# First expert pair's token dispatch rebuilt as slot-major accumulation plus PE transposes, with the routing tail reordered and the DMA scratch size set explicitly

A Trainium2 kernel in Tile, reviewed for correctness before it was run.

## The reference

~~~python
import jax, jax.numpy as jnp
from jax import lax
import numpy as np
D_MODEL = 1024
BATCH = 1
SEQ = 512
DEPTH = 1
HEAD_DIM = 64
N_ATTN_HEADS = 8
ATTN_WIDTH = N_ATTN_HEADS * HEAD_DIM
N_SGU_GROUPS = 8
SGU_GROUP_DIM = 64
SGU_WIDTH = N_SGU_GROUPS * SGU_GROUP_DIM
MIX_WIDTH = ATTN_WIDTH + SGU_WIDTH
IN_WIDTH = 3 * ATTN_WIDTH + 2 * SGU_WIDTH
DILATION_PATTERNS = ((128, 1), (512, 4), (2048, 16))
SGU_CHUNK = 128
ROPE_THETA = 500000.0
ROT_DIM = HEAD_DIM // 4
N_GROUPS = 4
EXPERTS_PER_GROUP = 8
TOP_K = 2
EXPERT_FF = 256
LN_EPS = 1e-5
NEG_INF = -1e30
DEEPNORM_ALPHA = (2 * DEPTH) ** 0.25
DEEPNORM_BETA = (8 * DEPTH) ** -0.25
kernel_name = "hybrid_dilated_attn_sgu_hmoe_deepnorm"
def layer_norm(x, g, b):
    xf = x.astype(jnp.float32)
    mu = jnp.mean(xf, -1, keepdims=True)
    xc = xf - mu
    var = jnp.mean(xc * xc, -1, keepdims=True)
    return xc * lax.rsqrt(var + LN_EPS) * g.astype(jnp.float32) + b.astype(jnp.float32)
def rope_tables(positions):
    inv = ROPE_THETA ** (-jnp.arange(0, ROT_DIM, 2, dtype=jnp.float32) / ROT_DIM)
    ang = positions.astype(jnp.float32)[..., None] * inv
    return jnp.cos(ang)[:, :, None, :], jnp.sin(ang)[:, :, None, :]
def apply_partial_rope(t, cos, sin):
    half = ROT_DIM // 2
    t1, t2 = t[..., :half], t[..., half:ROT_DIM]
    return jnp.concatenate([t1 * cos - t2 * sin, t2 * cos + t1 * sin, t[..., ROT_DIM:]], -1)
def dilated_window_attention(q, k, v, window, dilation):
    B, S, H, Dh = q.shape
    d = dilation
    L = S // d
    w_sub = window // d
    blk = min(w_sub, L)
    nb = -(-L // blk)
    Lp = nb * blk
    def to_blocks(t):
        t = t.reshape(B, L, d, H, Dh)
        t = jnp.pad(t, ((0, 0), (0, Lp - L), (0, 0), (0, 0), (0, 0)))
        return t.reshape(B, nb, blk, d, H, Dh)
    qb, kb, vb = to_blocks(q), to_blocks(k), to_blocks(v)
    def with_prev(t):
        prev = jnp.pad(t, ((0, 0), (1, 0), (0, 0), (0, 0), (0, 0), (0, 0)))[:, :nb]
        return jnp.concatenate([prev, t], axis=2)
    kk, vv = with_prev(kb), with_prev(vb)
    s = jnp.einsum('bnqrhe,bnkrhe->bnrhqk', qb, kk) * (Dh ** -0.5)
    qi = jnp.arange(blk)[:, None]
    kj = jnp.arange(2 * blk)[None, :]
    dist = qi + blk - kj
    key_pos = jnp.arange(nb)[:, None, None] * blk - blk + kj[None]
    valid = (dist >= 0) & (dist <= w_sub) & (key_pos >= 0)
    valid = valid[None, :, None, None]
    s = jnp.where(valid, s, NEG_INF)
    m = jnp.max(s, -1)
    p = jnp.where(valid, jnp.exp(s - m[..., None]), 0.0)
    l = jnp.sum(p, -1)
    m_t = jnp.moveaxis(m, -1, 2)
    l_t = jnp.moveaxis(l, -1, 2)
    o = jnp.einsum('bnrhqk,bnkrhe->bnqrhe', p, vv) / l_t[..., None]
    o = o.reshape(B, Lp, d, H, Dh)[:, :L].reshape(B, S, H, Dh)
    m_t = m_t.reshape(B, Lp, d, H)[:, :L].reshape(B, S, H)
    l_t = l_t.reshape(B, Lp, d, H)[:, :L].reshape(B, S, H)
    return o, m_t, l_t
def dilated_mixture_attention(q, k, v):
    res = [dilated_window_attention(q, k, v, w, d) for (w, d) in DILATION_PATTERNS]
    m_all = jnp.stack([r[1] for r in res], 0)
    l_all = jnp.stack([r[2] for r in res], 0)
    o_all = jnp.stack([r[0] for r in res], 0)
    wts = l_all * jnp.exp(m_all - jnp.max(m_all, 0, keepdims=True))
    o = jnp.sum(wts[..., None] * o_all, 0) / jnp.sum(wts, 0)[..., None]
    B, S, H, Dh = q.shape
    return o.reshape(B, S, H * Dh)
def spatial_gating(u, vs, ln_g, ln_b, w_spatial, b_spatial):
    B, S, _ = u.shape
    u = jax.nn.gelu(u.astype(jnp.float32), approximate=False)
    vs = layer_norm(jax.nn.gelu(vs.astype(jnp.float32), approximate=False), ln_g, ln_b)
    vc = vs.reshape(B, S // SGU_CHUNK, SGU_CHUNK, N_SGU_GROUPS, SGU_GROUP_DIM)
    causal = jnp.tril(jnp.ones((SGU_CHUNK, SGU_CHUNK), jnp.float32))
    w = w_spatial.astype(jnp.float32) * causal
    z = jnp.einsum('gts,bcsge->bctge', w, vc)
    z = z + b_spatial.astype(jnp.float32).T[None, None, :, :, None]
    return u * z.reshape(B, S, SGU_WIDTH)
def hierarchical_moe(h, w_group, b_group, w_expert, b_expert, w_gate_up, w_down):
    B, S, D = h.shape
    t = h.reshape(B * S, D)
    g_logits = (t @ w_group + b_group).astype(jnp.float32)
    p_group = jax.nn.softmax(g_logits, -1)
    g_onehot = jax.nn.one_hot(jnp.argmax(g_logits, -1), N_GROUPS, dtype=jnp.float32)
    p_sel = jnp.sum(p_group * g_onehot, -1)
    e_logits = (jnp.einsum('td,gde->tge', t, w_expert) + b_expert).astype(jnp.float32)
    e_sel = jnp.einsum('tge,tg->te', e_logits, g_onehot)
    top_vals, top_idx = lax.top_k(e_sel, TOP_K)
    top_w = jax.nn.softmax(top_vals, -1)
    e_gate = jnp.einsum('tk,tke->te', top_w,
                        jax.nn.one_hot(top_idx, EXPERTS_PER_GROUP, dtype=jnp.float32))
    gate = g_onehot[:, :, None] * e_gate[:, None, :] * p_sel[:, None, None]
    y = jnp.zeros((B * S, D), jnp.float32)
    for g in range(N_GROUPS):
        gu = jnp.einsum('td,edf->tef', t, w_gate_up[g]).astype(jnp.float32)
        a, b = gu[..., :EXPERT_FF], gu[..., EXPERT_FF:]
        act = jax.nn.silu(a) * b * gate[:, g, :, None]
        y = y + jnp.einsum('tef,efd->td', act, w_down[g].astype(jnp.float32))
    return y.reshape(B, S, D)
def setup_inputs(seed: int = 0) -> dict:
    key = jax.random.key(seed)
    ks = jax.random.split(key, 18)
    f32 = jnp.float32
    x = jax.random.normal(ks[0], (BATCH, SEQ, D_MODEL), f32)
    positions = (jax.random.randint(ks[1], (BATCH, 1), 0, 4096, dtype=jnp.int32)
                 + jnp.arange(SEQ, dtype=jnp.int32)[None, :])
    col_scale = jnp.concatenate([jnp.ones((2 * ATTN_WIDTH,), f32),
                                 jnp.full((ATTN_WIDTH,), DEEPNORM_BETA, f32),
                                 jnp.ones((2 * SGU_WIDTH,), f32)])
    w_in = jax.random.normal(ks[2], (DEPTH, D_MODEL, IN_WIDTH), f32) * (D_MODEL ** -0.5) * col_scale
    sgu_ln_g = 1.0 + 0.1 * jax.random.normal(ks[3], (DEPTH, SGU_WIDTH), f32)
    sgu_ln_b = 0.02 * jax.random.normal(ks[4], (DEPTH, SGU_WIDTH), f32)
    w_spatial = jax.random.normal(ks[5], (DEPTH, N_SGU_GROUPS, SGU_CHUNK, SGU_CHUNK), f32) * (SGU_CHUNK ** -0.5)
    b_spatial = 1.0 + 0.1 * jax.random.normal(ks[6], (DEPTH, N_SGU_GROUPS, SGU_CHUNK), f32)
    w_out = jax.random.normal(ks[7], (DEPTH, MIX_WIDTH, D_MODEL), f32) * (MIX_WIDTH ** -0.5) * DEEPNORM_BETA
    ln1_g = 1.0 + 0.1 * jax.random.normal(ks[8], (DEPTH, D_MODEL), f32)
    ln1_b = 0.02 * jax.random.normal(ks[9], (DEPTH, D_MODEL), f32)
    w_group = jax.random.normal(ks[10], (DEPTH, D_MODEL, N_GROUPS), f32) * (D_MODEL ** -0.5)
    b_group = 0.01 * jax.random.normal(ks[11], (DEPTH, N_GROUPS), f32)
    w_expert = jax.random.normal(ks[12], (DEPTH, N_GROUPS, D_MODEL, EXPERTS_PER_GROUP), f32) * (D_MODEL ** -0.5)
    b_expert = 0.01 * jax.random.normal(ks[13], (DEPTH, N_GROUPS, EXPERTS_PER_GROUP), f32)
    w_gate_up = jax.random.normal(ks[14], (DEPTH, N_GROUPS, EXPERTS_PER_GROUP, D_MODEL, 2 * EXPERT_FF), f32) * (D_MODEL ** -0.5)
    w_down = jax.random.normal(ks[15], (DEPTH, N_GROUPS, EXPERTS_PER_GROUP, EXPERT_FF, D_MODEL), f32) * (EXPERT_FF ** -0.5) * DEEPNORM_BETA
    ln2_g = 1.0 + 0.1 * jax.random.normal(ks[16], (DEPTH, D_MODEL), f32)
    ln2_b = 0.02 * jax.random.normal(ks[17], (DEPTH, D_MODEL), f32)
    return {"x": x, "positions": positions, "w_in": w_in, "sgu_ln_g": sgu_ln_g,
            "sgu_ln_b": sgu_ln_b, "w_spatial": w_spatial, "b_spatial": b_spatial,
            "w_out": w_out, "ln1_g": ln1_g, "ln1_b": ln1_b, "w_group": w_group,
            "b_group": b_group, "w_expert": w_expert, "b_expert": b_expert,
            "w_gate_up": w_gate_up, "w_down": w_down, "ln2_g": ln2_g, "ln2_b": ln2_b}
def reference(x, positions, w_in, sgu_ln_g, sgu_ln_b, w_spatial, b_spatial, w_out,
              ln1_g, ln1_b, w_group, b_group, w_expert, b_expert, w_gate_up, w_down,
              ln2_g, ln2_b):
    B, S, _ = x.shape
    cos, sin = rope_tables(positions)
    h = x.astype(jnp.float32)
    for layer in range(DEPTH):
        proj = h @ w_in[layer]
        a0 = ATTN_WIDTH
        q = proj[..., 0:a0].reshape(B, S, N_ATTN_HEADS, HEAD_DIM).astype(jnp.float32)
        k = proj[..., a0:2 * a0].reshape(B, S, N_ATTN_HEADS, HEAD_DIM).astype(jnp.float32)
        v = proj[..., 2 * a0:3 * a0].reshape(B, S, N_ATTN_HEADS, HEAD_DIM).astype(jnp.float32)
        u = proj[..., 3 * a0:3 * a0 + SGU_WIDTH]
        vs = proj[..., 3 * a0 + SGU_WIDTH:]
        q = apply_partial_rope(q, cos, sin)
        k = apply_partial_rope(k, cos, sin)
        attn_out = dilated_mixture_attention(q, k, v)
        sgu_out = spatial_gating(u, vs, sgu_ln_g[layer], sgu_ln_b[layer],
                                 w_spatial[layer], b_spatial[layer])
        mix = jnp.concatenate([attn_out, sgu_out], -1) @ w_out[layer].astype(jnp.float32)
        h = layer_norm(DEEPNORM_ALPHA * h + mix, ln1_g[layer], ln1_b[layer])
        moe = hierarchical_moe(h, w_group[layer], b_group[layer], w_expert[layer],
                               b_expert[layer], w_gate_up[layer], w_down[layer])
        h = layer_norm(DEEPNORM_ALPHA * h + moe, ln2_g[layer], ln2_b[layer])
    return h.astype(x.dtype)
_drawn_inputs = setup_inputs
def setup_inputs(seed=0):
    import zlib
    import numpy as np
    out = dict(_drawn_inputs(seed))
    spreads = {}
    factors = {'sgu_ln_g': 2.899, 'sgu_ln_b': 8.0, 'b_group': 22.491, 'b_expert': 8.0, 'ln2_b': 2.896}
    for name, (base, spread) in spreads.items():
        noise = np.random.default_rng([zlib.crc32(name.encode()), seed]).standard_normal(out[name].shape)
        drawn = base * np.exp(spread * noise) if base else spread * noise
        out[name] = __import__('jax').numpy.asarray(drawn.astype(out[name].dtype))
    for name, factor in factors.items():
        out[name] = (out[name] * factor).astype(out[name].dtype)
    return out
~~~

## The kernel before

This version passed the check below.

Parts that the change does not touch are left out, as marked.

~~~python
import math
from contextlib import ExitStack
import numpy as np
import concourse.bass as bass
import concourse.tile as tile
from concourse import mybir
from concourse.masks import make_identity
F32 = mybir.dt.float32
F32R = mybir.dt.float32r
BF16 = mybir.dt.bfloat16
I32 = mybir.dt.int32
U32 = mybir.dt.uint32
AF = mybir.ActivationFunctionType
ALU = mybir.AluOpType
AX = mybir.AxisListType
PSUM = bass.MemoryType.PSUM
DRAM = bass.MemoryType.DRAM
S = 512
D = 1024
H = 8
HD = 64
NT = 4
KD = 8
NE = 32
CAP = 64
NPAIR = NE // 2
FF = 256
ALPHA = 2.0 ** 0.25
EPS = 1e-5
THETA = 500000.0
ROT = 16
BIG = 1.0e30
def row_bc(ap, n, parts=128):
    return bass.AP(tensor=ap.tensor, offset=ap.offset, ap=[[0, parts], [1, n]])
def rsqrt_dve(nc, pool, y, var, n, name):
    v = pool.tile([128, n], F32, name=name + "_v")
    s = pool.tile([128, n], F32, name=name + "_s")
# ... lines 38 to 44 left out
def layer(tc, I, out):
# ... lines 46 to 54 left out
    def open_pool(name, side="left", space=None):
# ... lines 56 to 61 left out
        p = es.enter_context(tc.tile_pool(**kw))
# ... lines 63 to 77 left out
    def ps_acc():
        return ps_pj.tile([128, 512], F32, name="acc", bufs=4)
    def ps_t():
        return ps_tp.tile([128, 4, 128], F32, name="tp", bufs=2)
    def ps_s():
        return ps_sc.tile([128, 512], F32, name="sc", bufs=2)
    def bc(t, shape):
        return t.to_broadcast(shape)
    h_dram = dram.tile([S, D], F32, name="h_dram")
    x_sb = const.tile([128, NT, D], F32, name="x_sb")
    ident = const.tile([128, 128], F32, name="ident")
    mT = [mixp.tile([128, 2, KD, 128], F32R, name=f"mT{i}") for i in range(NT)]
    BLK = [0, 512, 2048, 1536, 1024]
    raws = {}
    def load_w(b, k, n=2):
        raw = pj.tile([128, 2, 512], F32, name="w_raw", bufs=4)
# ... lines 94 to 111 left out
    xTh = pj.tile([128, KD, S], F32R, name="xTh")
    xTl = pj.tile([128, KD, S], F32R, name="xTl")
# ... lines 114 to 124 left out
    cos2 = sgp.tile([128, NT, 2, 8], F32, name="cos2")
    sin2 = sgp.tile([128, NT, 2, 8], F32, name="sin2")
    MAG = 1.5 * 2.0 ** 23
    def rope_tables():
        pos_i = sgp.tile([4, 128], I32, name="pos_i")
        pool_e.dma_start(out=pos_i, in_=I["positions"].rearrange("a (i p) -> (a i) p", p=128))
        pos_f = sgp.tile([4, 128], F32, name="pos_f")
# ... lines 132 to 134 left out
        pos = sgp.tile([128, NT], F32, name="pos")
        dve.tensor_copy(pos, tp[:, 0, 0:4])
        inv = np.float32(THETA) ** (-np.arange(0, ROT, 2, dtype=np.float32) / np.float32(ROT))
        invt = sgp.tile([128, 8], F32, name="invt")
        for j in range(8):
            pool_e.memset(invt[:, j:j + 1], float(inv[j]))
        def tl(name, *shape):
            return sgp.tile([128, *shape], F32, name=name)
        ang, nrd, nhi, nlo, red = (tl(n, NT, 8) for n in ("ang", "nrd", "nhi", "nlo", "red"))
        dve.tensor_tensor(ang, bc(pos[:, :, None], [128, NT, 8]), bc(invt[:, None, :], [128, NT, 8]), op=ALU.mult)
        TWO_PI = 2.0 * math.pi
# ... lines 146 to 166 left out
        PI_LO = float(np.nextafter(np.float32(math.pi), np.float32(0)))
# ... lines 168 to 178 left out
    abias = seq.tile([128, 4, 128], F32, name="abias")
    def attention_bias():
        def tl(name):
            return sgp.tile([128, 128], F32, name=name)
# ... lines 183 to 203 left out
    sg_g = sgp.tile([128, 512], F32, name="sg_g")
    sg_b = sgp.tile([128, 512], F32, name="sg_b")
    wsT = sgp.tile([128, 8, 128], F32, name="wsT")
    bsp = sgp.tile([128, 8], F32, name="bsp")
    bsp8 = sgp.tile([8, 128], F32, name="bsp8")
    ws = sgp.tile([128, 8, 128], F32, name="ws")
# ... lines 210 to 225 left out
    kh = seq.tile([128, 2, 4, S], F32R, name="kh")
    kl = seq.tile([128, 4, S], F32R, name="kl")
    half = [slice(0, 64), slice(64, 128)]
    v_sb = seq.tile([128, NT, 512], F32, name="v_sb")
    vs_sb = sgp.tile([128, NT, 512], F32, name="vs_sb")
    u_sb = sgp.tile([128, NT, 512], F32, name="u_sb")
# ... lines 232 to 234 left out
    def proj_block(b, evac, first=None):
        acc = [ps_acc() for _ in range(NT)]
        ws_ = {}
        def w(k):
            if k not in ws_:
# ... lines 240 to 242 left out
                wh = pj.tile([128, 512], F32R, name="w_hi", bufs=6)
                wl = pj.tile([128, 512], F32R, name="w_lo", bufs=6)
# ... lines 245 to 278 left out
    def rope_evac(parts, nb):
        def f(i, acc):
            t = pj.tile([128, H, HD], F32, name="qk_nat", bufs=4)
# ... lines 282 to 284 left out
            a = pj.tile([128, H, 2, 8], F32, name="rope_a", bufs=2)
            b = pj.tile([128, H, 2, 8], F32, name="rope_b", bufs=2)
# ... lines 287 to 290 left out
            def tr():
                tp = ps_t()
                for j in range(4):
                    pe.transpose(out=tp[:, j], in_=tf[:, j * 128:(j + 1) * 128], identity=ident)
                parts(i, tp)
            at(nb, 3 + i, tr)
        return f
    mv = sgp.tile([128, NT, 2], F32, name="mv")
    def vs_evac(i, acc):
        act.activation(vs_sb[:, i], acc, AF.Gelu)
        st = sgp.tile([128, 6], F32, name="st", bufs=2)
        dve.bn_stats(st, vs_sb[:, i])
        dve.bn_aggr(mv[:, i], st)
    def sgu_norm():
        rs = sgp.tile([128, NT], F32, name="rs")
        var4 = sgp.tile([128, NT], F32, name="var4")
# ... lines 307 to 311 left out
    def sgu_z(gg):
        zp = ps_tp.tile([128, 2, NT, 64], F32, name="tp", bufs=2)
        for z in range(2):
            g = gg * 2 + z
            pe.matmul(zp[:, z], wsT[:, g], vs_sb[:, :, g * 64:(g + 1) * 64], start=True, stop=True)
        for z in range(2):
            g = gg * 2 + z
            us = u_sb[:, :, g * 64:(g + 1) * 64]
            dve.scalar_tensor_tensor(us, zp[:, z], bsp[:, g:g + 1], us, op0=ALU.add, op1=ALU.mult)
    def sgu_tr(i):
        tp = ps_t()
        for j in range(4):
            pe.transpose(out=tp[:, j], in_=u_sb[:, i, j * 128:(j + 1) * 128], identity=ident)
        hi = mT[i][:, 0, 4:8]
        act.activation(hi, tp, AF.Copy)
        dve.tensor_tensor(mT[i][:, 1, 4:8], tp, hi.bitcast(F32), op=ALU.subtract)
    PTs, outs = {}, {}
    def softmax(h, i, sc):
        hp, par = h // 2, h % 2
        n = 128 * (i + 1)
        q = qs[par][i][:, hp]
        pe.matmul(sc[:, 0:n], q, kh[:, par, hp, 0:n], start=True, stop=False)
        pe.matmul(sc[:, 0:n], q[half[par]], kl[half[par], hp, 0:n], start=False, stop=True)
        st4 = seq.tile([128, 4], F32, name="st4", bufs=8)
        P = (seq if i < NT - 1 else late_p[0]).tile([128, n], F32, name=f"P{i}", bufs=2)
# ... lines 337 to 343 left out
    LOOK = 5
    EARLY = 5
    Ps = {}
    def start_unit(z):
        if z < len(units):
            Ps[z] = softmax(*units[z], ps_s())
    def first_half(w, mm):
        seg = tc.manual_schedule(engines={mybir.EngineType.DVE, mybir.EngineType.Activation})
        seg.__enter__()
        w(0)
        wt = ps_t()
        for z in range(6):
            pe.transpose(out=wt[:, z % 4], in_=ident, identity=ident)
        x_transpose(0, 0)
        for z in range(4):
            pe.transpose(out=wt[:, z % 4], in_=ident, identity=ident)
        x_split(0, 0)
        nxt = [(i, kk) for kk in range(2) for i in range(NT)][1:]
        for i in range(NT):
            mm(i, 0)
            if i == 0:
# ... lines 365 to 369 left out
                x_split(*nxt.pop(0))
            else:
                x_transpose(*nxt[0])
                mm(i, 1)
# ... lines 374 to 391 left out
    sgu_norm()
    proj_block(3, lambda i, acc: act.activation(u_sb[:, i], acc, AF.Gelu))
    for gg in range(4):
        at(4, 3 + gg // 2, sgu_z, gg)
    at(4, 5, sgu_tr, 0)
    at(4, 6, sgu_tr, 1)
    act.preload_act_table(AF.Exp)
    for z in range(EARLY):
        at(4, (3, 3, 5, 7, 7)[z], start_unit, z)
    proj_block(4, lambda i, acc: (act.copy if i % 2 else dve.tensor_copy)(v_sb[:, i], acc))
    sgu_tr(2)
    sgu_tr(3)
    close_pool("pj")
    close_pool("sgp")
    NSLOT = 20
    slots = [None] * NSLOT
    wq = []
    def wslots(a, b, side):
        p = open_pool(f"w{a}", side=side)
        for z in range(a, b):
            slots[z] = lambda z=z: p.tile([128, 2048], F32, name=f"wc{z}")
        return p
    def wslots_in(p, z, tag):
        slots[z] = lambda: p.tile([128, 2048], F32, name=f"wc{z}", tag=tag)
    w0 = wslots(0, 6, "right")
    wo_raw = w0.tile([128, 4, 512], F32, name="wo_raw")
    wslots_in(w0, 11, "wo_raw")
    ln1_g = w0.tile([128, D], F32, name="ln1_g")
    for i, z in enumerate((12, 13, 15, 18)):
        wslots_in(mixp, z, f"mT{i}")
    def wfill(n):
        for src in srcs[len(wq):n]:
            t = slots[len(wq) % NSLOT]()
            if isinstance(t, list):
                for z in range(2):
                    sp.dma_start(out=t[z], in_=src[:, z * D:z * D + D])
            else:
                sp.dma_start(out=t, in_=src)
                t = [t[:, z * D:z * D + D] for z in range(2)]
# ... lines 431 to 437 left out
    KORD = [4, 5, 6, 7, 0, 1, 2, 3]
    wo = [opA.tile([128, 4, 512], F32R, name=f"wo{z}") for z in range(4)]
# ... lines 440 to 444 left out
    def wo_split(n, k):
        z = KORD.index(k)
        wh, wl = woh[n, k], wol[n, k] = wo[z // 2][:, z % 2 * 2], wo[z // 2][:, z % 2 * 2 + 1]
        act.activation(wh, wo_raw[:, k % 4], AF.Copy)
        e = dve if n or z in (2, 6) else pool_e
        e.tensor_tensor(wl, wo_raw[:, k % 4], wh.bitcast(F32), op=ALU.subtract)
    wo_seq = [(n, k) for n in range(2) for k in KORD]
# ... lines 452 to 460 left out
    wfill(6)
    def op_mm(acc, n, i, k):
        wh, wl = woh[n, k], wol[n, k]
        first, last = k == KORD[0], k == KORD[-1]
        mh, ml = mT[i][:, 0, k], mT[i][:, 1, k]
        pe.matmul(acc, mh, wh, start=first, stop=False)
        pe.matmul(acc, mh, wl, start=False, stop=False)
        pe.matmul(acc, ml, wh, start=False, stop=last)
    ep = open_pool("ep", side="right")
    wr = ep.tile([128, KD, 40], F32, name="wr")
# ... lines 471 to 478 left out
    def pv_pair(hp):
        outs[hp] = ps_s() if hp == 2 else ps_acc()
        for j in range(NT):
            for par in range(2):
                h = 2 * hp + par
                a = 16 - 4 * j if par else 5 * j
                pe.matmul(outs[hp][half[par], j * 128:512], v_sb[:, j, h * 64:(h + 1) * 64],
                          PTs[hp][:, a:a + 4 - j].rearrange("p a b -> p (a b)"), start=(j == 0), stop=(j == NT - 1))
# ... lines 487 to 490 left out
    def finish_unit(z):
        h, i = units[z]
        hp, par = h // 2, h % 2
        if hp not in PTs:
            PTs[hp] = aw.tile([128, 20, 128], F32, name="PT", bufs=2)
        tp = ps_t()
        P = Ps.pop(z)
        for j in range(i + 1):
            pe.transpose(out=tp[:, i - j if par else j], in_=P[:, j * 128:(j + 1) * 128], identity=ident)
        a, d = (16 - 4 * i, 5) if par else (i, 4)
        (act.copy if z % 2 else dve.tensor_copy)(PTs[hp][:, a:a + d * i + 1:d], tp[:, 0:i + 1])
    for z in range(EARLY, LOOK):
        start_unit(z)
    accs = {}
    op_done = set()
    def op_first(i, kk):
        if i not in accs:
            accs[i] = ps_acc() if i < 2 else ps_s()
        op_mm(accs[i], 0, i, KORD[kk])
        op_done.add((i, kk))
    fills = [(i, kk) for i in range(NT) for kk in range(4)]
    FZ = (6, 7, 9, 11, 13, 18, 20, 23, 28, 29, 31, 31)
    WZ = (1, 3, 5, 8, 14, 18, 27, 29)
    for z in range(len(units)):
# ... lines 515 to 520 left out
        if z == 12:
            early_loads()
        if z % 8 == 2 and z > 8:
            pv_pair(z // 8 - 1)
    pv_pair(3)
# ... lines 526 to 529 left out
    keep_p = open_pool("keep")
    w7 = wslots(6, 11, "left")
    ln1_b = w7.tile([128, D], F32, name="ln1_b")
    slots[19] = lambda: [p.tile([128, D], F32, name=f"wc19{n[-1]}", tag=n) for p, n in ((w0, "ln1_g"), (w7, "ln1_b"))]
    op = open_pool("op")
    early = op.tile([128, 784], F32, name="early", tag="S0")
    wrb = early[:, 0:320].rearrange("p (k a) -> p k a", k=KD)
    gb8 = early[0:8, 320:576].rearrange("p (z k) -> p z k", z=2)
    onesf, wsum = early[:, 576:704], early[:, 704:784]
    gbT = op.tile([128, 2, 8], F32, name="gbT")
    lg = op.tile([128, NT, 40], F32, name="lg")
    lb = op.tile([128, 40], F32, name="lb")
    eps = op.tile([128, 1], F32, name="eps")
    pool_e.memset(eps, EPS)
    csum = op.tile([128, 40], F32, name="csum")
# ... lines 545 to 551 left out
    def router_weights():
        tp = ps_t()
        for z in range(2):
            pe.transpose(out=tp[:, z, 0:8], in_=gb8[:, z], identity=ident[0:8, 0:8])
        dve.tensor_copy(gbT, tp[:, 0:2, 0:8])
        pool_e.tensor_tensor(wrb, wr, bc(gbT[:, 1, :, None], [128, KD, 40]), op=ALU.mult)
        pool_e.tensor_tensor(wr, wr, bc(gbT[:, 0, :, None], [128, KD, 40]), op=ALU.mult)
    def router_sums():
        cp = ps_s()
        pe.matmul(cp[:, 0:80], onesf, wsum, start=True, stop=True)
        dve.tensor_copy(csum, cp[:, 0:40])
        dve.tensor_tensor(lb, lb, cp[:, 40:80], op=ALU.add)
    st1 = op.tile([128, NT, 2, 6], F32, name="st1")
    rTs, lps = {}, {}
    def resid(i, n, acc):
        xs = x_sb[:, i, n * 512:(n + 1) * 512]
        dve.scalar_tensor_tensor(xs, xs, ALPHA, acc, op0=ALU.mult, op1=ALU.add)
        dve.bn_stats(st1[:, i, n], xs)
    def r_transpose(i, n):
        rTs[i, n] = op.tile([128, 4, 128], F32, name="rT", bufs=2)
        tp = ps_t()
        for j in range(4):
            k = n * 4 + j
            pe.transpose(out=tp[:, j], in_=x_sb[:, i, k * 128:(k + 1) * 128], identity=ident)
        act.copy(rTs[i, n], tp)
    def logit_mm(i, n):
        if n == 0:
            lps[i] = ps_s()
        for k in range(n * 4, n * 4 + 4):
            pe.matmul(lps[i][:, 0:40], rTs[i, n][:, k % 4], wr[:, k], start=(k == 0), stop=(k == KD - 1))
    mv1s = {}
    def ln1_stats(i):
        mv1 = op.tile([128, 6], F32, name="mv1", bufs=4)
# ... lines 585 to 589 left out
        dve.tensor_tensor(mv1[:, 5:6], mv1[:, 4:5], mv1[:, 3:4], op=ALU.mult)
    def ln1_apply(i, cut):
        mv1 = mv1s[i]
        cs = [slice(a, b) for a, b in ((cut, 512), (max(cut, 512), D)) if a < b]
        for c in cs:
            xs = x_sb[:, i, c]
            act.activation(xs, xs, AF.Identity, bias=mv1[:, 5:6], scale=mv1[:, 3:4])
        for c in cs:
            xs = x_sb[:, i, c]
            pool_e.tensor_tensor(xs, xs, ln1_g[:, c], op=ALU.mult)
            pool_e.tensor_tensor(xs, xs, ln1_b[:, c], op=ALU.add)
    def ln1_rest(i, cut, part=None):
        mv1 = mv1s[i]
        xs = x_sb[:, i, 0:cut]
        if part in (None, 0):
            dve.scalar_tensor_tensor(xs, xs, mv1[:, 0:1], ln1_g[:, 0:cut], op0=ALU.subtract, op1=ALU.mult)
        if part in (None, 1):
            dve.scalar_tensor_tensor(xs, xs, mv1[:, 3:4], ln1_b[:, 0:cut], op0=ALU.mult, op1=ALU.add)
    def h_out(i):
        sp.dma_start(out=h_dram[i * 128:(i + 1) * 128, :], in_=x_sb[:, i])
    def logit_out(i):
        mv1 = mv1s[i]
        dve.scalar_tensor_tensor(lg[:, i], csum, mv1[:, 4:5], lps[i][:, 0:40], op0=ALU.mult, op1=ALU.add)
        dve.scalar_tensor_tensor(lg[:, i], lg[:, i], mv1[:, 3:4], lb, op0=ALU.mult, op1=ALU.add)
    def iota(name, shape, pattern, base=0, cm=0, dt=F32, keep=False):
        t = (keep_p if keep else op).tile(shape, dt, name=name)
        pool_e.iota(t, pattern=pattern, base=base, channel_multiplier=cm, allow_small_or_imprecise_dtypes=True)
        return t
    iota_t = iota("iota_t", [128, 128], [[1, 128]], base=-(1 << 20), keep=True)
    iota_v = iota("iota_v", [128, 2, CAP], [[1024, 2], [1, CAP]], keep=True)
    iota_n = iota("iota_n", [128, NE], [[1, NE]], keep=True)
    iota_g = iota("iota_g", [128, 4, 8], [[1, 4], [0, 8]])
    iota_c = iota("iota_c", [128, NE], [[1024, NE]], base=CAP)
    iota_8 = iota("iota_8", [128, NE], [[8, NE]], dt=BF16)
    iota_p = iota("iota_p", [128, NPAIR], [[-2048, NPAIR]])
    ones = op.tile([128, 128], BF16, name="ones")
    tri = op.tile([128, 128], BF16, name="tri")
    pool_e.memset(ones, 1.0)
    pool_e.affine_select(out=tri, in_=ones, pattern=[[1, 128]], compare_op=ALU.is_gt, fill=0.0, base=0, channel_multiplier=-1)
    vals = keep_p.tile([128, NT, 2, 6], BF16, name="vals")
    pool_e.iota(vals[:, :, :, 0], pattern=[[0, 8]], base=0, channel_multiplier=1, allow_small_or_imprecise_dtypes=True)
    pool_e.iota(vals[:, :, :, 1], pattern=[[128, 4], [0, 2]], base=0, channel_multiplier=0, allow_small_or_imprecise_dtypes=True)
    pool_e.memset(vals[:, :, :, 2], -float(1 << 20))
    def small(name, *shape, dt=F32, keep=False):
        return (keep_p if keep else op).tile([128, *shape], dt, name=name)
# ... lines 635 to 637 left out
    ei = small("ei", NT, 8, dt=U32)
    emask = small("emask", NT, NE, keep=True)
    A = small("A", NT, 2, NE, dt=BF16)
    Ab = small("Ab", NT, NE, dt=BF16)
# ... lines 642 to 646 left out
    slot = small("slot", NT, 2)
    slotp = small("slotp", NPAIR, NT, 2, keep=True)
    rks = {}
    def route_pick(a, b):
# ... lines 651 to 665 left out
        dve.tensor_tensor(Ab[:, a:b], A[:, a:b, 0], A[:, a:b, 1], op=ALU.add)
    def route_rank(a, b):
        if not rks:
            rks[0] = ps_s()[:, 0:NT * NE].rearrange("p (i e) -> p i e", i=NT)
        for i in range(a, b):
            for j in range(i + 1):
                pe.matmul(rks[0][:, i], tri if j == i else ones, Ab[:, j], start=(j == 0), stop=False)
            pe.matmul(rks[0][:, i], ones, iota_8, start=False, stop=True)
    def route_gates(a, b):
        n = b - a
        dve.tensor_tensor(ex5[:, a:b, 0:4], lg[:, a:b, 0:4], bc(g8[:, a:b, 0:1], [128, n, 4]), op=ALU.subtract)
# ... lines 677 to 687 left out
        dve.tensor_copy(vals[:, a:b, :, 5], gres[:, a:b])
    def route_slots(i):
        dve.tensor_tensor(t2, A[:, i], bc(rks[0][:, i, None, :], [128, 2, NE]), op=ALU.mult)
        dve.tensor_reduce(slot[:, i], t2, axis=AX.X, op=ALU.add)
        dve.tensor_tensor(slotp[:, :, i], bc(slot[:, i, None, :], [128, NPAIR, 2]), bc(iota_p[:, :, None], [128, NPAIR, 2]),
                          op=ALU.add)
    def route_spill():
        Ag = op.tile([128, NT, 2, NE], F32, name="Ag", tag="S0")
# ... lines 696 to 698 left out
        dve.tensor_tensor(emask, emask, Ag[:, :, 0], op=ALU.mult)
        ct = ps_s()
        for i in range(NT):
            pe.matmul(ct[:, 0:NE], ones, Ab[:, i], start=(i == 0), stop=(i == NT - 1))
        cmax = small("cmax", 1)
        dve.tensor_reduce(cmax, ct[:, 0:NE], axis=AX.X, op=ALU.max)
        cmax_i = small("cmax_i", 1, dt=I32, keep=True)
        dve.tensor_copy(cmax_i, cmax)
        return cmax_i
    sels, tgs, tis = {}, {}, {}
    def pair_sel(p, a, b):
        if p >= NPAIR:
            return
        if p not in sels:
            sels[p] = (op.tile([128, 8, 128], BF16, name=f"sel{p}") if p < 3 else
                       keep_p.tile([128, 8, 128], BF16, name="sel", bufs=1))
        n = 2 * (b - a)
        dve.tensor_tensor(sels[p][:, 2 * a:2 * b], bc(iota_v.rearrange("p a b -> p (a b)")[:, None, :], [128, n, 128]),
                          bc(slotp[:, p, a:b].rearrange("p i z -> p (i z)")[:, :, None], [128, n, 128]), op=ALU.is_equal)
    def pair_list(p, ip, a, b):
        for z in range(8):
            pe.matmul(ip[:, a:b], sels[p][:, z], vals[:, z // 2, z % 2, a:b], start=(z == 0), stop=(z == 7))
    def pair_tok(p, ip, n):
        tgs[p] = keep_p.tile([128, 2], F32, name="tg", bufs=5)
        tis[p] = keep_p.tile([128, 1], I32, name="ti", bufs=5)
        dve.tensor_reduce(tgs[p][:, 0:n], ip[:, 0:3 * n].rearrange("p (a b) -> p a b", a=n), axis=AX.X, op=ALU.add)
        if p <= 2:
            dve.tensor_scalar(tis[p], tgs[p][:, 0:1], float(1 << 20), float(S - 1), op0=ALU.add, op1=ALU.min)
        else:
            dve.tensor_scalar(tis[p], tgs[p][:, 0:1], float(1 << 20), None, op0=ALU.add)
    def gather(p):
        pool_e.indirect_dma_start(out=xgs[p % 2], out_offset=None, in_=h_dram[:, :],
                                  in_offset=bass.IndirectOffsetOnAxis(ap=tis[p][:, 0:1], axis=0),
                                  bounds_check=S - 1, oob_is_err=False)
    def gate_up(p, xT, k, gp):
        for z in range(2):
            zs = slice(64 * z, 64 * z + 64)
            w = wq[6 * p + 2 * (k // 4) + z]
            pe.matmul(gp[zs], xT[k // 4][:, k % 4, zs], w[k % 4 // 2][:, k % 2 * 512:k % 2 * 512 + 512],
                      start=(k == 0), stop=(k == KD - 1))
    S0 = []
    def slots_of(i):
        pair_sel(0, i, i + 1)
        if not S0:
            t = op.tile([128, NT, 128], F32, name="S0")
            S0.extend(t[:, j] for j in range(NT))
        dve.tensor_tensor(S0[i], sels[0][:, 2 * i], sels[0][:, 2 * i + 1], op=ALU.add)
    def spread(acc, k, tiles, start=True, stop=True):
        for i in tiles:
            pe.matmul(acc[:, k % 4 * 128:k % 4 * 128 + 128], x_sb[:, i].rearrange("s (q k) -> s k q", k=KD)[:, k], S0[i],
                      start=(start and i == tiles[0]), stop=(stop and i == tiles[-1]))
    for kk, k in enumerate(KORD):
        if kk == 4:
            seg.__exit__(None, None, None)
            seg = tc.manual_schedule(engines={mybir.EngineType.DVE, mybir.EngineType.Activation, mybir.EngineType.Pool, mybir.EngineType.SP})
            seg.__enter__()
        for i in range(NT):
            if (i, kk) not in op_done:
                op_mm(accs[i], 0, i, k)
        if kk == 5:
            router_weights()
        if kk > 2:
            wo_next()
        wfill({0: 7, 4: 8, 6: 9, 7: 10}.get(kk, 0))
    resid(0, 0, accs[0])
    for i in range(1, NT):
# ... lines 765 to 770 left out
    L = NT - 1
    acc1 = {}
    def op_second(i, kk):
        if i not in acc1:
            acc1[i] = ps_acc()
        if (1, i, kk) not in op_done:
            op_mm(acc1[i], 1, i, KORD[kk])
            op_done.add((1, i, kk))
    for i in range(NT):
        for kk in range(KD):
            if i == L - 1 and kk == 4:
                for z in range(2):
                    op_second(L, z)
                wfill(15)
            op_second(i, kk)
            if i == 1 and kk == 0:
                router_sums()
            if i > 0 and kk == (1 if i < L else 2):
                r_transpose(i - 1, 1)
            if i > 0 and kk == (3 if i < L else 4):
                logit_mm(i - 1, 1)
                logit_out(i - 1)
                route_pick(i - 1, i)
                ln1_apply(i - 1, 512 if i < L else 0)
                if i < L:
                    ln1_rest(i - 1, 512)
            if i == L and kk == 3:
                wfill(17)
            if i == L and kk == 6:
                wfill(18)
            if kk == 5:
                r_transpose(i, 0)
            if kk == 7:
                logit_mm(i, 0)
                if i > 0:
                    route_rank(i - 1, i)
        resid(i, 1, acc1[i])
        if i < L:
            ln1_stats(i)
        if i > 0:
            route_slots(i - 1)
            slots_of(i - 1)
            if i < L:
                h_out(i - 1)
                for p in (1, 2):
                    pair_sel(p, i - 1, i)
        if i < L:
            wfill((13, 14, 16)[i])
    xg12 = opA.tile([128, 2, D], F32, name="xg12", tag="wo3")
    xgs = [xg12[:, p] for p in range(2)]
    h_out(L - 1)
    wfill(19)
    r_transpose(L, 1)
    ln1_stats(L)
    xT0 = [op.tile([128, 4, 128], F32, name="rT", bufs=2) for _ in range(2)]
    x0f = [t.rearrange("p k s -> p (k s)") for t in xT0]
    parts = [ps_acc() for _ in range(4)]
    def part(ks):
        for k in ks:
            spread(parts[k // 4], k, range(L))
    ln1_apply(L, 256)
    act.preload_act_table(AF.Exp)
    for k in (0, 4):
        spread(parts[k // 4], k, [0, 1], stop=False)
    logit_mm(L, 1)
    logit_out(L)
    route_pick(L, NT)
    for k in (0, 4):
        spread(parts[k // 4], k, [2], start=False)
    part([1, 2, 3])
    act.copy(x0f[0], parts[0])
    ln1_rest(L, 256)
    h_out(L)
    route_rank(L, NT)
    route_slots(L)
    slots_of(L)
    part([5, 6, 7])
    act.copy(x0f[1], parts[1])
    for k in range(4):
        spread(parts[2], k, [L])
    for p in (1, 2):
        pair_sel(p, L - 1, NT)
    ip0 = ps_t().rearrange("p a b -> p (a b)")
    ips = [ip0[:, 8 * p:8 * p + 6] for p in range(3)]
    for p in (1, 2, 0):
        pair_list(p, ips[p], 0, 3)
    for k in range(4, KD):
        spread(parts[3], k, [L])
    dve.tensor_tensor(emask, rks[0], bc(iota_c[:, None, :], [128, NT, NE]), op=ALU.is_ge)
    for kk in range(2):
        dve.tensor_tensor(x0f[kk], x0f[kk], parts[2 + kk], op=ALU.add)
        pair_tok(kk + 1, ips[kk + 1], 1)
        gather(kk + 1)
    pair_tok(0, ips[0], 1)
    route_gates(0, NT)
    act.preload_act_table(AF.Silu)
    gp = ps_acc()
    for k in range(KD):
        gate_up(0, xT0, k, gp)
        if k == 0:
            pair_sel(3, 0, NT)
        if k == 5:
            cmax_i = route_spill()
        if k == 6:
            for p in range(3):
                pair_list(p, ips[p], 3, 6)
            for p in range(3):
                dve.tensor_reduce(tgs[p][:, 1:2], ips[p][:, 3:6], axis=AX.X, op=ALU.add)
    gspill = emask
    close_pool("op")
    close_pool("ep")
    mo = open_pool("mo")
    wk = open_pool("wk")
    ybuf = wk.tile([128, 2, D], F32R, name="ybuf")
    xTm = wk.tile([128, 2, 4, 128], F32, name="xTm")
    def one_hot(p, tg):
        G = wk.tile([128, S], F32R, name="G", bufs=2)
        for i in range(NT):
            pool_e.tensor_scalar(G[:, i * 128:i * 128 + 128], iota_t, 128.0 * i, tg[:, 0:1], op0=ALU.add, op1=ALU.is_equal)
        return G
    def transposed(xg, between=()):
        xv = xg.rearrange("s (q k) -> s k q", k=KD)
        for kk in range(2):
            tp = ps_t()
            for j in range(4):
                pe.transpose(out=tp[:, j], in_=xv[:, kk * 4 + j], identity=ident)
            (act.copy if kk else dve.tensor_copy)(xTm[:, kk], tp)
            for c in between:
                combine(*c)
            between = ()
        return [xTm[:, kk] for kk in range(2)]
    def gated(gp, gates):
        sa = mo.tile([128, FF], F32, name="sa", bufs=1)
        act.activation(sa, gp[:, 0:FF], AF.Silu)
        dve.scalar_tensor_tensor(sa, sa, gates, gp[:, FF:], op0=ALU.mult, op1=ALU.mult)
        return sa
    def act_transposed(sa):
        av = sa.rearrange("s (q c) -> s c q", c=2)
        tp = ps_acc().rearrange("p (c s) -> p c s", c=4)
        for c in range(2):
            pe.transpose(out=tp[:, c], in_=av[:, c], identity=ident)
        aT = mo.tile([128, 2, 128], F32, name="aT", bufs=1)
        act.copy(aT, tp[:, 0:2])
        return aT
    def down(p, aT):
        dp = [ps_acc() for _ in range(2)]
        for n in range(2):
            for c in range(2):
# ... lines 919 to 923 left out
        for n in range(2):
# ... lines 925 to 927 left out
            dve.tensor_tensor(yl, dp[n], yh.bitcast(F32), op=ALU.subtract)
    def combine(p, G, i, n, acc=None, wide=False):
        cb = ps_acc() if wide or (acc is not None and i % 2 == 0) else ps_s()
        g = G[:, i * 128:(i + 1) * 128]
        ns = slice(n * 512, n * 512 + 512)
        pe.matmul(cb, g, ybuf[:, 0, ns], start=True, stop=False)
        pe.matmul(cb, g, ybuf[:, 1, ns], start=False, stop=True)
        ys = x_sb[:, i, ns]
        if acc is None:
            dve.tensor_tensor(ys, ys, cb, op=ALU.add)
        else:
            dve.scalar_tensor_tensor(ys, ys, 1.0, cb, op0=ALU.mult, op1=ALU.add, accum_out=acc)
    def fetch(p):
        if p < NPAIR:
            ip = ps_acc()
            pair_list(p, ip, 0, 6)
            pair_tok(p, ip, 2)
            gather(p)
    xTs = {}
    left = []
    AT_K = [0, 0, 0, 0, 0, 5, 5, 5, 5]
    LAST_K = [0, 0, 2, 4, 6, 6, 6, 6, 6]
    for p in range(NPAIR):
        if not p:
            G = one_hot(p, tgs[p])
            left = []
        else:
            gp = ps_acc()
            xT = xTs.pop(p)
            for k in range(KD):
                gate_up(p, xT, k, gp)
                if k == 0:
                    G = one_hot(p, tgs[p])
                    pair_sel(p + 3, 0, NT)
                at_k = AT_K if p + 1 < NPAIR else LAST_K
                for z in range(at_k[k], at_k[k + 1]):
                    combine(*left[z], wide=p + 1 < NPAIR and z in (1, 3, 4))
        wfill(6 * p + 4 + NSLOT)
        sa = gated(gp, tgs[p][:, 1:2])
        if p + 1 < NPAIR:
            xTs[p + 1] = transposed(xgs[(p + 1) % 2], left[5:6])
        fetch(p + 3)
        aT = act_transposed(sa)
        for c in left[6:]:
            combine(*c, wide=c is left[7])
        down(p, aT)
        wfill(6 * p + 6 + NSLOT)
        left = [(p, G, i, n) for i in range(NT) for n in range(2)]
    ln2 = slots[6]().rearrange("p (a d) -> p a d", a=2)
    ln2_g, ln2_b = ln2[:, 0], ln2[:, 1]
    pool_e.dma_start(out=ln2_g, in_=row_bc(I["ln2_g"], D))
    pool_e.dma_start(out=ln2_b, in_=row_bc(I["ln2_b"], D))
    o2 = [slots[z]().rearrange("p (a d) -> p a d", a=2) for z in (7, 8)]
    o_sb = [o2[i // 2][:, i % 2] for i in range(NT)]
    eps2 = mo.tile([128, 1], F32, name="eps2")
    pool_e.memset(eps2, EPS / ALPHA ** 2)
    act.preload_act_table(AF.Sqrt)
    st2 = mo.tile([128, NT, 8], F32, name="st2")
    def ln2_stats(i):
        t = st2[:, i]
        dve.tensor_scalar(t[:, 2:3], t[:, 0:1], t[:, 1:2], -1.0 / D, op0=ALU.add, op1=ALU.mult)
        act.activation(o_sb[i], x_sb[:, i], AF.Square, bias=t[:, 2:3], accum_out=t[:, 3:4])
        act.activation(t[:, 4:5], t[:, 3:4], AF.Sqrt, bias=eps2, scale=1.0 / D)
    def ln2_rstd(i):
# ... lines 992 to 994 left out
    def ln2_high(i, cut):
        t = st2[:, i]
        o = o_sb[i][:, cut:]
        act.activation(o, x_sb[:, i, cut:], AF.Identity, bias=t[:, 6:7], scale=t[:, 5:6])
        pool_e.tensor_tensor(o, o, ln2_g[:, cut:], op=ALU.mult)
        pool_e.tensor_tensor(o, o, ln2_b[:, cut:], op=ALU.add)
    def ln2_low(i, cut):
        t = st2[:, i]
        for c in (slice(0, 512), slice(512, cut)) if cut > 512 else (slice(0, cut),):
            o = o_sb[i][:, c]
            dve.scalar_tensor_tensor(o, x_sb[:, i, c], t[:, 2:3], ln2_g[:, c], op0=ALU.add, op1=ALU.mult)
            dve.scalar_tensor_tensor(o, o, t[:, 5:6], ln2_b[:, c], op0=ALU.mult, op1=ALU.add)
            sp.dma_start(out=out_d[:, i, c], in_=o)
# ... lines 1008 to 1010 left out
    for i in range(NT):
        for n in range(2):
            combine(NPAIR - 1, G, i, n, acc=st2[:, i, n:n + 1])
        if i > 1:
            ln2_rstd(i - 2)
# ... lines 1016 to 1031 left out
    full = nc.values_load(cmax_i[0:1, 0:1], min_val=0, max_val=S)
    ctr = small("ctr", 1, keep=True)
    pool_e.memset(ctr, 0.0)
    order.__exit__(None, None, None)
    with tc.If(full > CAP):
        with tc.For_i(0, NE, 1) as e:
            def wload(z, src):
                t = slots[z]()
                sp.dma_start(out=t, in_=src.rearrange("a p f -> p (a f)"))
                return t
            og = [wload(c, wgu_d[bass.ds(e, 1), :, c * 2048:(c + 1) * 2048]) for c in range(2)]
            od = wload(2, wd_d[bass.ds(e, 1)])
            em = mo.tile([128, NE], F32, name="em")
            dve.tensor_scalar(em, iota_n, ctr, None, op0=ALU.is_equal)
            eg = mo.tile([128, NT, NE], F32, name="eg", tag="aT")
            dve.tensor_tensor(eg, gspill, bc(em[:, None, :], [128, NT, NE]), op=ALU.mult)
            og_t = mo.tile([128, NT], F32, name="og_t")
            dve.tensor_reduce(og_t, eg, axis=AX.X, op=ALU.add)
            dve.tensor_scalar(ctr, ctr, 1.0, None, op0=ALU.add)
            for i in range(NT):
                ho = xgs[i % 2]
                sp.dma_start(out=ho, in_=h_dram[i * 128:(i + 1) * 128, :])
                xT = transposed(ho)
                gp = ps_acc()
                for k in range(KD):
                    pe.matmul(gp, xT[k // 4][:, k % 4], og[k // 4][:, (k % 4) * 512:(k % 4) * 512 + 512],
                              start=(k == 0), stop=(k == KD - 1))
                aT = act_transposed(gated(gp, og_t[:, i:i + 1]))
                dp = [ps_acc() for _ in range(2)]
                for n in range(2):
                    for c in range(2):
                        pe.matmul(dp[n], aT[:, c], od[:, c * 1024 + n * 512:c * 1024 + n * 512 + 512],
                                  start=(c == 0), stop=(c == 1))
                for n in range(2):
                    ys = x_sb[:, i, n * 512:(n + 1) * 512]
                    dve.tensor_tensor(ys, ys, dp[n], op=ALU.add)
        for i in range(NT):
            for n in range(2):
                dve.tensor_reduce(st2[:, i, n:n + 1], x_sb[:, i, n * 512:n * 512 + 512], axis=AX.X, op=ALU.add)
            ln2_stats(i)
            ln2_rstd(i)
            ln2_low(i, D)
    for n in list(stacks)[::-1]:
        close_pool(n)
_INS = ["x", "positions", "w_in", "sgu_ln_g", "sgu_ln_b", "w_spatial", "b_spatial", "w_out", "ln1_g", "ln1_b",
        "w_group", "b_group", "w_expert", "b_expert", "w_gate_up", "w_down", "ln2_g", "ln2_b"]
def kernel(**inputs):
    import concourse.bacc as _bacc
    from concourse.bass_utils import run_bass_kernel_spmd as _run
    nc = _bacc.Bacc("TRN2", target_bir_lowering=False, num_devices=1)
    arrays, I = {}, {}
    for name in _INS:
        a = np.ascontiguousarray(inputs[name])
        arrays[f"in_{name}"] = a
        I[name] = nc.dram_tensor(f"in_{name}", a.shape, mybir.dt.from_np(a.dtype), kind="ExternalInput").ap()
    o = nc.dram_tensor("out_h", (1, S, D), F32, kind="ExternalOutput").ap()
    with tile.TileContext(nc) as tc:
        layer(tc, I, o)
    r = _run(nc, [arrays], core_ids=[0])
    return r.results[0]["out_h"]
~~~

## The change

The first expert pair gets its tokens from SBUF by a one-hot matmul. The change makes the one-hot matrix the stationary operand and streams 512 columns of `x_sb` per matmul, so four token tiles accumulate into two PSUM banks. The result is copied to `xg0` and transposed on the PE into `xT0`. The rank, slot and selection steps move later to suit the new order, and list building for pairs 0 to 2 is placed inside the first gate/up loop. A smaller DMA scratch makes room for `xg0`.

~~~diff
--- before.py
+++ after.py
@@ -742,12 +742,21 @@
         if not S0:
             t = op.tile([128, NT, 128], F32, name="S0")
             S0.extend(t[:, j] for j in range(NT))
         dve.tensor_tensor(S0[i], sels[0][:, 2 * i], sels[0][:, 2 * i + 1], op=ALU.add)
-    def spread(acc, k, tiles, start=True, stop=True):
-        for i in tiles:
-            pe.matmul(acc[:, k % 4 * 128:k % 4 * 128 + 128], x_sb[:, i].rearrange("s (q k) -> s k q", k=KD)[:, k], S0[i],
-                      start=(start and i == tiles[0]), stop=(stop and i == tiles[-1]))
+    xa = []
+    def spread(i):
+        if not xa:
+            xa.extend(ps_acc() for _ in range(2))
+        for n in range(2):
+            pe.matmul(xa[n], S0[i], x_sb[:, i, n * 512:n * 512 + 512], start=(i == 0), stop=(i == NT - 1))
+    def transposed(xg, xT):
+        xv = xg.rearrange("s (q k) -> s k q", k=KD)
+        for kk in range(2):
+            tp = ps_t()
+            for j in range(4):
+                pe.transpose(out=tp[:, j], in_=xv[:, kk * 4 + j], identity=ident)
+            (act.copy if kk else dve.tensor_copy)(xT[kk], tp)
     for kk, k in enumerate(KORD):
         if kk == 4:
             seg.__exit__(None, None, None)
             seg = tc.manual_schedule(engines={mybir.EngineType.DVE, mybir.EngineType.Activation, mybir.EngineType.Pool, mybir.EngineType.SP})
@@ -801,74 +810,70 @@
             if kk == 5:
                 r_transpose(i, 0)
             if kk == 7:
                 logit_mm(i, 0)
-                if i > 0:
+                if 0 < i < L:
                     route_rank(i - 1, i)
         resid(i, 1, acc1[i])
         if i < L:
             ln1_stats(i)
-        if i > 0:
-            route_slots(i - 1)
-            slots_of(i - 1)
-            if i < L:
-                h_out(i - 1)
-                for p in (1, 2):
-                    pair_sel(p, i - 1, i)
+        if i == 1:
+            route_slots(0)
+            slots_of(0)
+        if 0 < i < L:
+            h_out(i - 1)
+        if i == 1:
+            for p in (1, 2):
+                pair_sel(p, 0, 1)
         if i < L:
             wfill((13, 14, 16)[i])
     xg12 = opA.tile([128, 2, D], F32, name="xg12", tag="wo3")
     xgs = [xg12[:, p] for p in range(2)]
     h_out(L - 1)
     wfill(19)
+    spread(0)
     r_transpose(L, 1)
+    route_rank(L - 1, L)
     ln1_stats(L)
-    xT0 = [op.tile([128, 4, 128], F32, name="rT", bufs=2) for _ in range(2)]
-    x0f = [t.rearrange("p k s -> p (k s)") for t in xT0]
-    parts = [ps_acc() for _ in range(4)]
-    def part(ks):
-        for k in ks:
-            spread(parts[k // 4], k, range(L))
-    ln1_apply(L, 256)
+    route_slots(1)
+    slots_of(1)
+    ln1_apply(L, 0)
     act.preload_act_table(AF.Exp)
-    for k in (0, 4):
-        spread(parts[k // 4], k, [0, 1], stop=False)
     logit_mm(L, 1)
     logit_out(L)
+    spread(1)
     route_pick(L, NT)
-    for k in (0, 4):
-        spread(parts[k // 4], k, [2], start=False)
-    part([1, 2, 3])
-    act.copy(x0f[0], parts[0])
-    ln1_rest(L, 256)
     h_out(L)
     route_rank(L, NT)
+    route_slots(2)
+    slots_of(2)
+    spread(2)
     route_slots(L)
     slots_of(L)
-    part([5, 6, 7])
-    act.copy(x0f[1], parts[1])
-    for k in range(4):
-        spread(parts[2], k, [L])
+    spread(L)
+    xg0 = op.tile([128, D], F32, name="xg0")
+    act.copy(xg0[:, 0:512], xa[0])
+    dve.tensor_copy(xg0[:, 512:D], xa[1])
+    xT0 = [op.tile([128, 4, 128], F32, name="rT", bufs=2) for _ in range(2)]
+    transposed(xg0, xT0)
     for p in (1, 2):
-        pair_sel(p, L - 1, NT)
-    ip0 = ps_t().rearrange("p a b -> p (a b)")
+        pair_sel(p, 1, NT)
+    ip0 = ps_s()
     ips = [ip0[:, 8 * p:8 * p + 6] for p in range(3)]
-    for p in (1, 2, 0):
-        pair_list(p, ips[p], 0, 3)
-    for k in range(4, KD):
-        spread(parts[3], k, [L])
     dve.tensor_tensor(emask, rks[0], bc(iota_c[:, None, :], [128, NT, NE]), op=ALU.is_ge)
-    for kk in range(2):
-        dve.tensor_tensor(x0f[kk], x0f[kk], parts[2 + kk], op=ALU.add)
-        pair_tok(kk + 1, ips[kk + 1], 1)
-        gather(kk + 1)
-    pair_tok(0, ips[0], 1)
-    route_gates(0, NT)
-    act.preload_act_table(AF.Silu)
     gp = ps_acc()
     for k in range(KD):
         gate_up(0, xT0, k, gp)
-        if k == 0:
+        if k == 2:
+            for p in (1, 2, 0):
+                pair_list(p, ips[p], 0, 3)
+            for p in (1, 2):
+                pair_tok(p, ips[p], 1)
+                gather(p)
+            pair_tok(0, ips[0], 1)
+            route_gates(0, NT)
+            act.preload_act_table(AF.Silu)
+        if k == 4:
             pair_sel(3, 0, NT)
         if k == 5:
             cmax_i = route_spill()
         if k == 6:
@@ -887,9 +892,9 @@
         G = wk.tile([128, S], F32R, name="G", bufs=2)
         for i in range(NT):
             pool_e.tensor_scalar(G[:, i * 128:i * 128 + 128], iota_t, 128.0 * i, tg[:, 0:1], op0=ALU.add, op1=ALU.is_equal)
         return G
-    def transposed(xg, between=()):
+    def next_transposed(xg, between=()):
         xv = xg.rearrange("s (q k) -> s k q", k=KD)
         for kk in range(2):
             tp = ps_t()
             for j in range(4):
@@ -964,9 +969,9 @@
                     combine(*left[z], wide=p + 1 < NPAIR and z in (1, 3, 4))
         wfill(6 * p + 4 + NSLOT)
         sa = gated(gp, tgs[p][:, 1:2])
         if p + 1 < NPAIR:
-            xTs[p + 1] = transposed(xgs[(p + 1) % 2], left[5:6])
+            xTs[p + 1] = next_transposed(xgs[(p + 1) % 2], left[5:6])
         fetch(p + 3)
         aT = act_transposed(sa)
         for c in left[6:]:
             combine(*c, wide=c is left[7])
@@ -1050,9 +1055,9 @@
             dve.tensor_scalar(ctr, ctr, 1.0, None, op0=ALU.add)
             for i in range(NT):
                 ho = xgs[i % 2]
                 sp.dma_start(out=ho, in_=h_dram[i * 128:(i + 1) * 128, :])
-                xT = transposed(ho)
+                xT = next_transposed(ho)
                 gp = ps_acc()
                 for k in range(KD):
                     pe.matmul(gp, xT[k // 4][:, k % 4], og[k // 4][:, (k % 4) * 512:(k % 4) * 512 + 512],
                               start=(k == 0), stop=(k == KD - 1))
@@ -1077,9 +1082,9 @@
         "w_group", "b_group", "w_expert", "b_expert", "w_gate_up", "w_down", "ln2_g", "ln2_b"]
 def kernel(**inputs):
     import concourse.bacc as _bacc
     from concourse.bass_utils import run_bass_kernel_spmd as _run
-    nc = _bacc.Bacc("TRN2", target_bir_lowering=False, num_devices=1)
+    nc = _bacc.Bacc("TRN2", target_bir_lowering=False, num_devices=1, dynamic_dma_scratch_size=8192)
     arrays, I = {}, {}
     for name in _INS:
         a = np.ascontiguousarray(inputs[name])
         arrays[f"in_{name}"] = a
~~~

## The check

The check is the build for the chip, then a run in the instruction-level simulator with its race detector on. The run must end, and the outputs must be finite and agree with the reference within bounds. The ways it can end:

A. it passes
B. a data race: two accesses to the same memory (SBUF, PSUM or DRAM) that nothing orders, a PSUM bank conflict among them
C. a semaphore race: a wait that different increments can meet, or an increment or clear that is not ordered with a wait and can change what the wait sees
D. deadlock or hang: instructions wait on each other for ever, whether the build finds the cycle, the simulator stops, or the run times out
E. NaN or inf turns up in an output or on the way
F. wrong values: finite, but they differ from the reference by more than the check allows
G. a read of memory that was never written or still holds another tile's data, or an access out of bounds
H. the build refuses the kernel: no space, an operand or instruction that the hardware rules do not allow, or a check of the builder such as low-precision accumulation
I. the chip stops the program with an error

## The review, before the run

**Layout of the new dispatch.** `pe.matmul(xa[n], S0[i], x_sb[:, i, n * 512:n * 512 + 512], ...)` gives S0ᵀ·h, which is [slot, 512 columns] and fills one bank. `transposed` takes `xg.rearrange("s (q k) -> s k q", k=KD)` and transposes block k to [q, slot]. That is the layout the old `spread` wrote, and `gate_up` still reads it as `xT[k // 4][:, k % 4, zs]`. Empty slots give zero rows, as before.

**Accumulation in `xa`.** Each half owns a bank. `start` is set only for i=0 and `stop` only for i=3, and nothing else writes those banks between. The copies into `xg0` follow the last `spread(L)`.

**Tag "acc", 4 slots.** `acc1[0..3]` are each released by `resid(i, 1, acc1[i])`. After the loop, two `xa` and one `gp` are live, so at most three.

**Tag "sc", 2 slots.** This is the tightest count, because `ip0` moved here from "tp".
- After i=3, kk=7, `lps[3]` and `rks[0]` are live.
- `logit_out(L)` frees `lps[3]`, and `ip0` takes that slot at its first write, at k=2.
- The `emask` comparison is the last visible read of `rks[0]`, and it comes before the gate/up loop.
- `ct` in `route_spill` at k=5 takes the `rks` slot while `ip0` lives on to k=6. Two live tiles, two slots, no cycle.

**Tag "tp".** It loses a long-lived tile, and the two that `transposed` adds are each released by their copy.

**Rank coverage.** The condition `0 < i < L` does tiles 0 and 1. `route_rank(L - 1, L)` does tile 2 after `route_pick(2, 3)` at i=3, kk=4, and `route_rank(L, NT)` does tile 3. `route_slots` and `slots_of` run for 0, 1, 2, 3, each after its rank and before its `spread`. A `start` on one column range of the rank bank clears bits of finished groups only, not their data.

**Selection coverage.** For pairs 1 and 2, `pair_sel(p, 0, 1)` and `pair_sel(p, 1, NT)` write all eight blocks; the second runs after all four `route_slots`. Pair 0 is complete through `slots_of`.

**Normalised rows.** `ln1_apply(L, 0)` yields slices 0:512 and 512:1024, so dropping `ln1_rest(L, 256)` leaves no column undone. It matches the treatment of tile 2. `spread(L)` and `h_out(L)` follow it. The logits come from the raw `r_transpose` copies, so routing does not move.

**Gather order.** All four `h_out` calls precede `gather(1)` and `gather(2)`. The DRAM tile carries the dependency.

**Reused SBUF.** `S0` shares its tag with `early`, whose last use is `router_sums` at i=1, kk=0. `S0` is first written later in that same iteration, and `Ag` takes the slot after `spread(L)`. `xT0` reuses "rT" after `logit_mm(L, 0)` and `logit_mm(L, 1)` have read the two older tiles.

**Gates.** `pair_list(..., 0, 3)` reads only the constant columns of `vals`. `route_gates` at k=2 precedes `route_spill` at k=5 and the 3:6 lists at k=6.

**Order on the manually scheduled engines.** Each moved DVE, Activation, Pool and SP instruction depends only on work written earlier. `wfill` does not refill the `ln1_g`/`ln1_b` slot until index 19, which is after `ln1_apply(L, 0)`.

**Names.** Both later callers use `next_transposed`, including the overflow loop.

**Space: the place deserving least trust.** `xg0` adds 4 KiB per partition to `op`. The Trainium skill's SBUF page gives a 16 KiB descriptor scratch; `dynamic_dma_scratch_size=8192` halves it and returns 8 KiB, a net gain of 4 KiB over a layout that already fitted. The cost is a smaller descriptor ring for GpSimd DMAs. At 16 bytes each, 8 KiB holds 512 descriptors per ring partition. An indirect gather moves 128 rows, and each `ln2` broadcast writes 128 rows. Both are far below that, even on few engines. Some early loads lie in omitted lines, so a small risk of refusal or a stall remains.

**Numerics.** One-hot fp32 products and identity transposes only move values. Tile 3's first 256 columns round slightly differently.

Chances: A 85%, B 2%, C 1%, D 4%, E 1%, F 2%, G 1%, H 3%, I 1%.

Forecast: A.

## The result

The version passed the check. It also gave the right result on a Trainium2 chip.

## Which parts matter

Each of these was run through the same check:

- the change without its part at lines 805 to 816 (from `if i > 0:`) of the kernel before: passed the check

## Why

**The new dispatch.** `pe.matmul(xa[n], S0[i], x_sb[:, i, n * 512:n * 512 + 512], start=(i == 0), stop=(i == NT - 1))` makes each half one accumulation group of 512 fp32 columns, exactly one bank. The calls come in the order `spread(0)`, `spread(1)`, `spread(2)`, `spread(L)`, so the one `start` is the first write in its bank. On a chip, had another tile been issued before tile 0, tile 0's `start` would have overwritten its partial sum, giving finite wrong rows (not run). `transposed` uses the same `(q k)` split as the old `spread`, so `gate_up` reads the layout it read before.

**Two "sc" slots.** This is the tightest count. After the second output-projection loop, `lps[3]` and `rks[0]` hold both slots.
- `logit_out(L)` is the last reader of `lps[3]`. `ip0` is first written at k == 2 of the first gate/up loop and takes that slot.
- The `emask` comparison, the last printed read of `rks[0]`, stands before the loop. `ct`, inside `route_spill` at k == 5, takes the slot it frees, while `ip0` is still read at k == 6.

Suppose the `emask` comparison stood after `route_spill`, leaving aside that `route_spill` itself multiplies `emask`. In code order, `ct`'s matmul would come first as the waiter, with `ip0` and `rks[0]` as holders. The release of `rks[0]` would then depend on a DVE instruction ordered behind the `cmax` reduction, which itself needs `ct`. With DVE held to code order, as the manual schedule entered earlier asks, that would be a cycle (not run).

**Routing coverage.** `if 0 < i < L` ranks tiles 0 and 1 in the loop. `route_rank(L - 1, L)` and `route_rank(L, NT)` add tiles 2 and 3. `route_slots` and `slots_of` run once for each tile before that tile's `spread`. `pair_sel(p, 0, 1)` with `pair_sel(p, 1, NT)` fills all eight blocks that `pair_list` reads. A missing range would leave blocks of `sels[p]` unwritten and read by the PE (not run).

The rank groups share one bank. The Trainium skill's PSUM page says that a group's first matmul clears status bits, not data, so finished ranks survive a later `start`.

**The run with a part left out.** Without the part at lines 805 to 816, the old loop body returns while the new calls after it stay. Tile 2 is then ranked twice, the slots of tiles 1 and 2 are computed twice, and tile 1's two selection blocks are rewritten for pairs 1 and 2. Each repeat writes the same values from the same inputs, and that version passed. The pass therefore does not hinge on the thinner loop body. The run does not test a dropped call.

**Tile 3.** `ln1_apply(L, 0)` covers 0:512 and 512:1024, so `ln1_rest(L, 256)` is not missed. `h_out(L)` and `spread(L)` follow it, and both gathers follow all the `h_out` calls. Keeping the cut at 256 while dropping `ln1_rest` would have left 256 columns unnormalised (not run).

**Names.** Both later callers became `next_transposed`. A leftover `transposed(ho)` would lack an argument and stop the build (not run).

**Space.** `xg0` costs 4 KiB per partition, and `dynamic_dma_scratch_size=8192` takes 8 KiB from the scratch that the review counted at 16 KiB. The build accepted the sum. No run shows whether `xg0` would have fitted without the smaller scratch, how near the descriptor ring comes to full, or whether the branch `tc.If(full > CAP)` was entered.

## On a chip

A simulator pass alone would leave open whether the smaller scratch is enough for the GpSimd queue, since the Trainium skill's page on debugging hangs names too many descriptors for the SBUF carveout as a cause of hangs. The chip run stated above gave the right result, which closes that for the inputs it used. Nothing shown says whether those inputs reach the overflow branch.

## The review in hindsight

The forecast was right. The step with the most at stake was the count of the two "sc" slots. It named the release of `lps[3]` by `logit_out(L)`, the last read of `rks[0]` before the gate/up loop, and the two tiles that then coexist, `ip0` and `ct`. The tile-by-tile check of `route_rank`, `route_slots` and `pair_sel` closed the risk of an unwritten or unranked block.

One step was weaker than it reads. The descriptor estimate sized each GpSimd DMA alone, "An indirect gather moves 128 rows, and each `ln2` broadcast writes 128 rows", although `gather(1)` and `gather(2)` are issued close together and may share the ring. The review kept a small chance of refusal or a stall there, and the build and the chip run bore out the outcome, not the estimate itself.

## What to carry to other kernels

When a PSUM tile moves from one tag to another, list the live tiles of the receiving tag in order of first write and find the last reader that frees each slot before the next one needs it. When per-tile calls are moved out of a loop, write out which tiles each remaining call covers, and check that the union is complete before the first consumer. In the run with the old loop body restored, calls that rewrote the same values from the same inputs were repeated and the check still passed; in another kernel, check that a repeated call overwrites rather than accumulates, that its inputs have not changed, and that it is ordered with the readers of its output.
